# A change to a kernel

A Trainium2 kernel in Tile. Each change is traced through the code before it is run; then its result is given, and at the end why.

## The inputs

From the reference program:

~~~python
D_MODEL = 2048
BATCH = 1
SEQ = 256
DEPTH = 2
GRID_W = 64
N_MEM = 256
EPS = 1e-6
SSM_GROUP = 16
SSM_STATE = 64
SSM_GROUPS = 48
SSM_WIDTH = SSM_GROUPS * SSM_GROUP
DN_HEADS = 6
DN_HEAD_DIM = 128
DN_WIDTH = DN_HEADS * DN_HEAD_DIM
DN_CONV = 5
DN_CHUNK = 64
ATT_HEADS = 8
ATT_KV_HEADS = 2
ATT_HEAD_DIM = 128
ATT_WIDTH = ATT_HEADS * ATT_HEAD_DIM
ATT_KV_WIDTH = ATT_KV_HEADS * ATT_HEAD_DIM
ATT_BLOCK = 128
ROPE_THETA = 10000.0
MEM_HEADS = 4
MEM_HEAD_DIM = 128
MEM_WIDTH = MEM_HEADS * MEM_HEAD_DIM
N_BRANCH = 4
BRANCH_WIDTHS = (SSM_WIDTH, DN_WIDTH, ATT_WIDTH, MEM_WIDTH)
BRANCH_OFFSETS = (0, SSM_WIDTH, SSM_WIDTH + DN_WIDTH, SSM_WIDTH + DN_WIDTH + ATT_WIDTH)
BRANCH_TOTAL = SSM_WIDTH + DN_WIDTH + ATT_WIDTH + MEM_WIDTH
IN_SPLITS = (
    SSM_WIDTH, SSM_WIDTH,
    DN_WIDTH, DN_WIDTH, DN_WIDTH, 2 * DN_HEADS, 2 * DN_HEADS, DN_WIDTH,
    ATT_WIDTH, ATT_KV_WIDTH, ATT_KV_WIDTH, ATT_WIDTH,
    MEM_WIDTH, MEM_WIDTH,
    N_BRANCH * D_MODEL,
)
~~~

The reference program's inputs, by name, type and shape:

~~~text
x: float32 [1, 256, 2048]
mem: float32 [1, 256, 2048]
norm_g: float32 [2, 2048]
w_in: float32 [2, 2048, 16408]
ssm_a_re: float32 [2, 2, 48, 64]
ssm_a_im: float32 [2, 2, 48, 64]
ssm_log_step: float32 [2, 2, 48]
ssm_b_re: float32 [2, 2, 48, 64, 16]
ssm_b_im: float32 [2, 2, 48, 64, 16]
ssm_c_re: float32 [2, 2, 48, 16, 64]
ssm_c_im: float32 [2, 2, 48, 16, 64]
ssm_d: float32 [2, 768]
ssm_w_glu: float32 [2, 768, 768]
ssm_b_glu: float32 [2, 768]
dn_conv: float32 [2, 2304, 5]
dn_a_log: float32 [2, 2, 6]
dn_dt_bias: float32 [2, 2, 6]
dn_norm_g: float32 [2, 128]
attn_q_norm: float32 [2, 128]
attn_k_norm: float32 [2, 128]
mem_norm_g: float32 [2, 2048]
w_mem_kv: float32 [2, 2048, 1024]
w_branch: float32 [2, 3072, 2048]
w_out: float32 [2, 2048, 2048]
final_norm_g: float32 [2048]
~~~

## The kernel

This version passes the check below. Parts that the changes do not touch are left out, as marked.

~~~python
import math
from contextlib import ExitStack
import numpy as np
import concourse.bass as bass
import concourse.tile as tile
from concourse import mybir
F32 = mybir.dt.float32
F32R = mybir.dt.float32r
AF = mybir.ActivationFunctionType
ALU = mybir.AluOpType
AX = mybir.AxisListType
AP = bass.AP
PSUM = bass.MemoryType.PSUM
DRAM = bass.MemoryType.DRAM
D_MODEL = 2048
# ... lines 16 to 19 left out
G_SSM, N_SSM, P_SSM = 48, 64, 16
SSM_W = 768
DN_H = 6
# ... lines 23 to 25 left out
HD = 128
KT = D_MODEL // 128
NT = SEQ // 128
CW = 1024
# ... lines 30 to 51 left out
BR_W = {"A": 768, "B": 768, "C": 1024, "M": 512}
BR_IX = {"A": 0, "B": 1, "C": 2, "M": 3}
class Unit:
    def __init__(self, kind, name, src, nk, layer, idx=0, br=None):
        self.kind, self.name, self.src, self.nk = kind, name, src, nk
        self.layer, self.idx, self.br = layer, idx, br
# ... lines 58 to 64 stand in the diff
    def add(kind, name, src, n=1, **kw):
        w = {"T": 256, "N": 512, "D": 128}[kind]
        for i in range(n // w):
            U.append(Unit(kind, name, (src[0], src[1] + i * w), KT, layer, i, **kw))
# ... lines 69 to 79 left out
        elif w in ("d0", "d1", "d2"):
# ... lines 81 to 90 left out
        elif w in ("zm", "zc", "zb", "za"):
# ... lines 92 to 110 left out
    for layer in range(DEPTH):
# ... lines 112 to 133 left out
        def put(name, v, p0=0):
            o, n = SMALL[name]
            out[l, p0:p0 + v.shape[0], o:o + n] = v
# ... lines 137 to 141 left out
        cw = inp["dn_conv"][l].reshape(3, DN_H, HD, 5)
# ... lines 143 to 152 left out
        st = np.broadcast_to(inp["ssm_log_step"][l][:, None, :], (2, N_SSM, G_SSM)).reshape(128, G_SSM)
# ... lines 154 to 162 left out
    def put(name, v):
        o, n = CONSTS[name]
        out[:, o:o + n] = v
# ... lines 166 to 181 left out
    def put(self, *tiles):
        self.free += tiles
class Meter:
    def __init__(self, eng, load, name, per, fixed):
        self._e, self._load, self._name, self._per, self._fixed = eng, load, name, per, fixed
    def __getattr__(self, name):
# ... lines 188 to 192 left out
            return f(*args, **kw)
# ... lines 194 to 199 stand in the diff
        self.ready, self.count, self.acts = set(), {}, {}
        self.fibers, self.deferred, self.tick_no, self.rank = [], [], 0, 0
        self.load = {"V": 0.0, "S": 0.0}
        self.V = Meter(tc.nc.vector, self.load, "V", 1.04e-3, 0.06)
        self.S = Meter(tc.nc.scalar, self.load, "S", 0.84e-3, 0.19)
        self.G, self.PE = tc.nc.gpsimd, tc.nc.tensor
# ... lines 206 to 214 left out
        self.banks = Bank([self.psb.tile([128, 512], F32, name=f"bank{i}") for i in range(4)])
        self.scr = Bank([t(f"scr{i}", [128, 512]) for i in range(NSCR)])
        st = t("stat", [128, 4, 8])
        self.stat = Bank([st[:, i] for i in range(4)])
        self.xm = t("xm", [128, NT * D_MODEL])
        self.gt = t("gt", [128, 2, 512])
# ... lines 221 to 223 left out
        self.nss, self.mss = (k[:, i, 0:4, :].rearrange("p i t -> p t i") for i in range(2))
        (self.ns, self.nr), (self.ms, self.mr) = ((k[:, i, 4, :], k[:, i, 5, :]) for i in range(2))
        self.x1 = [self.dram.tile([SEQ, D_MODEL], F32, name=f"x{i}") for i in range(1, DEPTH)]
        self.oTd = {br: self.dram.tile([BR_W[br], SEQ], F32, name=f"oT{br}") for br in "ABCM"}
        self.gd = {br: self.dram.tile([4, 128, NT, 512], F32, name=f"gates{br}") for br in "AB"}
    def slot(self, tag, name, shape, dt=F32):
        return self.const.tile(shape, dt, tag=tag, name=name)
    def act_tiles(self, i, name):
        a = self.slot(f"act{i}0", name + "0", [128, 8, 2, 256], F32R)
        return [a[:, 0:4], a[:, 4:8]] + [self.slot(f"act{i}{j}", f"{name}{j}", [128, 4, 2, 256], F32R) for j in (2, 3)]
    def spawn(self, gen, rank=None):
        self.fibers.append([self.tick_no, gen, self.rank if rank is None else rank])
        self.fibers.sort(key=lambda f: f[2])
    def wait(self, key):
        while key not in self.ready:
            yield 1
    def take(self, bank, n):
        while len(bank.free) < n:
            yield 1
        out, bank.free = bank.free[:n], bank.free[n:]
        return out
    def get(self, bank):
        return (yield from self.take(bank, 1))[0]
# ... lines 247 to 249 left out
        out, bank.free = bank.free[:n], bank.free[n:]
        return out
    def tick(self):
        self.tick_no += 1
        for e in self.load:
# ... lines 255 to 261 stand in the diff
                break
# ... lines 263 to 268 left out
    def need(self, key):
        guard = 0
        while key not in self.ready:
            self.tick()
            guard += 1
            assert guard < 100000, f"never ready: {key}"
    def stream_setup(self):
        self.queue, self.units = [], []
        for layer in range(DEPTH):
# ... lines 278 to 297 left out
            lo = self.lop.tile([128, CW], F32R, tag="lo", name="lo")
# ... lines 299 to 302 left out
    def run_unit(self, u, act, nt=NT):
        nc = self.nc
        acc = self.psa.tile([128, 2, 512], F32, tag="acc", name="acc")
        k = 0
        for j in range(u.nch):
            n = u.ch0 + j
            self.pump_split(n + self.AHEAD)
            self.pump_raw(n + self.AHEAD + 2)
            hi, lo = self.split.pop(n)
# ... lines 312 to 319 stand in the diff
                    wh, wl = hi[:, c:c + 512], lo[:, c:c + 512]
                    for t in range(2):
                        xh, xl = act[k // 4][:, k % 4, 0, t * 128:(t + 1) * 128], act[k // 4][:, k % 4, 1, t * 128:(t + 1) * 128]
                        o = acc[:, t, :]
                        nc.tensor.matmul(o, xh, wh, start=fl["start"], stop=False)
                        nc.tensor.matmul(o, xh, wl, start=False, stop=False)
                        nc.tensor.matmul(o, xl, wh, start=False, stop=fl["stop"])
                else:
                    xh, xl = act[k // 4][:, k % 4, 0, :], act[k // 4][:, k % 4, 1, :]
                    for t in range(u.cols // 128):
                        wh, wl = hi[:, c + t * 128:c + (t + 1) * 128], lo[:, c + t * 128:c + (t + 1) * 128]
                        o = acc[:, t, 0:256]
                        nc.tensor.matmul(o, wh, xh, start=fl["start"], stop=False)
# ... lines 333 to 338 stand in the diff
        if scale is None:
            self.S.activation(out=hi, in_=src, func=AF.Copy)
            self.V.tensor_tensor(out=lo, in0=src, in1=hi.bitcast(F32), op=ALU.subtract)
# ... lines 342 to 345 left out
    def T(self, out, in_):
        p = in_.shape[0]
        self.nc.tensor.transpose(out=out, in_=in_, identity=self.ident[0:p, 0:p])
# ... lines 349 to 361 left out
    def sm(self, l, name):
        o, n = SMALL[name]
        return self.small_t[:, o:o + n]
# ... lines 365 to 370 left out
    def sum_squares(self, ss, tok, t, i):
        s = yield from self.get(self.scr)
        self.S.activation(out=s, in_=tok[:, t, i * 512:(i + 1) * 512], func=AF.Square, accum_out=ss[:, t, i:i + 1])
        self.scr.put(s)
    def norm_scale(self, tok, stats):
# ... lines 376 to 387 stand in the diff
                for t in range(NT):
                    self.T(bank[:, i * 256 + t * 128:i * 256 + (t + 1) * 128], tok[:, t, (k + i) * 128:(k + i + 1) * 128])
            for i in range(2):
                s = g if isinstance(g, float) else g[:, k + i:k + i + 1]
# ... lines 392 to 411 stand in the diff
        sc = yield from self.get(self.banks)
# ... lines 413 to 419 left out
        st = yield from self.get(self.stat)
        self.V.tensor_reduce(out=st[:, 0:2], in_=sc.rearrange("p (t k) -> p t k", t=2), axis=AX.X, op=ALU.max, negate=True)
# ... lines 422 to 431 left out
        self.V.reciprocal(out=st[:, 6:8], in_=st[:, 4:6])
# ... lines 433 to 457 left out
        self.S.activation(out=o[:, 0:256], in_=ob[:, 0:256], func=AF.Copy, scale=0.5)
# ... lines 459 to 462 left out
    def done(self, key):
        self.count[key] = self.count.get(key, 0) - 1
        if self.count[key] <= 0:
            self.ready.add(key)
    def expect(self, key, n):
        self.count[key] = n
    def mem_fiber(self, l):
        yield from self.wait(("mq", l))
# ... lines 471 to 479 left out
    def att_fiber(self, l):
        nc = self.nc
        V = self.V
        yield from self.wait(("akv", l))
# ... lines 484 to 500 left out
        for t in range(NT):
            for i, (c, w) in enumerate(((0, 512), (512, 512), (1024, 256))):
# ... lines 503 to 506 left out
                self.scr.put(s)
# ... lines 508 to 515 stand in the diff
        V.tensor_scalar(out=self.att_s, in0=self.att_r[:, :, 0:ATT_H], scalar1=HD ** -0.5, scalar2=None, op0=ALU.mult)
        for t in range(NT):
            for i, (c, w, g) in enumerate(((0, 512, 0), (512, 512, 0), (1024, 256, 1))):
# ... lines 519 to 557 left out
    def dn_setup(self):
# ... lines 559 to 561 left out
        self.UA = [t(f"UA{i}", [128, 2, 2, 384]) for i in range(2)]
        self.gcol = t("gcol", [128, NT, 128])
        self.dnst = [t(f"dnst{i}", [128, 16]) for i in range(2)]
        self.dng = t("dng", [128, 4])
        self.Rd = self.dram.tile([2, DN_H, 4, SEQ], F32, name="Rd")
# ... lines 567 to 578 stand in the diff
        S.activation(out=e[0:64, 0:256], in_=e[0:64, 0:256], func=AF.Exp, scale=-1.0)
        S.activation(out=e[0:64, 0:256], in_=e[0:64, 0:256], func=AF.Ln, bias=self.onec[0:64])
        S.activation(out=self.dng[0:64, 0:1], in_=self.sm(l, "a_log")[0:64], func=AF.Exp)
        V.tensor_scalar(out=gb[64:128, 0:256], in0=gb[64:128, 0:256], scalar1=1.0, scalar2=-0.5, op0=ALU.add, op1=ALU.mult)
        V.scalar_tensor_tensor(out=z[0:64, 0:256], in0=z[0:64, 0:256], scalar=0.0, in1=e[0:64, 0:256], op0=ALU.max, op1=ALU.add)
        V.tensor_scalar(out=z[0:64, 0:256], in0=z[0:64, 0:256], scalar1=self.dng[0:64, 0:1], scalar2=-1.0, op0=ALU.mult, op1=ALU.mult)
        yield 0
        one = e[:, 256:512]
        V.memset(one, 1.0)
        R = self.Rb.rearrange("p a b c -> p (a b) c")
        V.memset(R[0:64], 0.0)
        for a in range(4):
            w = 256 - 64 * a
            V.tensor_tensor_scan(out=R[0:6, a, 64 * a:256], data0=one[0:6, 0:w], data1=z[0:6, 64 * a:256],
                                 initial=0.0, op0=ALU.mult, op1=ALU.add)
            w = 64 * a + 64
            V.tensor_tensor_scan(out=R[32:38, a, 0:w][:, ::-1], data0=one[32:38, 0:w], data1=z[32:38, 0:w][:, ::-1],
                                 initial=0.0, op0=ALU.mult, op1=ALU.add)
        yield 0
        for a in range(4):
            V.tensor_copy(out=gb[0:64, 64 * a:64 * a + 64], in_=R[0:64, a, 64 * a:64 * a + 64])
        for d in range(2):
            nc.gpsimd.dma_start(out=self.Rd[d], in_=R[32 * d:32 * d + DN_H])
        V.tensor_scalar(out=self.dng[:, 1:2], in0=self.sm(l, "dn_g"), scalar1=-0.5, scalar2=None, op0=ALU.mult)
        self.scr.put(z)
        self.scr.put(e)
        yield 1
        bank = yield from self.get(self.banks)
        for t in range(NT):
            self.T(bank[:, t * 128:(t + 1) * 128], gb[:, t * 128:(t + 1) * 128])
        self.scr.put(gb)
        yield 1
        S.activation(out=self.gcol, in_=bank[:, 0:256].rearrange("p (t r) -> p t r", t=2), func=AF.Copy)
        self.banks.put(bank)
        self.ready.add(("dab", l))
# ... lines 614 to 626 stand in the diff
                d = q - 2
                a, b = max(0, -d), 256 - max(0, d)
                V.scalar_tensor_tensor(out=c[:, a:b], in0=x[:, a + d:b + d], scalar=w[:, q:q + 1], in1=c[:, a:b],
                                       op0=ALU.mult, op1=ALU.add)
# ... lines 631 to 652 stand in the diff
                vts = [k1[:, 1280 + 256 * i:1536 + 256 * i].rearrange("p (t d) -> p t d", t=2) for i in range(2)]
            for i in range(2):
                h = 2 * g + i
                st, vt, UA = self.dnst[i], vts[i], self.UA[i]
# ... lines 657 to 731 left out
            for i in range(2):
                for q in range(4):
                    nc.sync.dma_start(out=T1[i][32 * q:32 * q + 32, :, 32 * q:32 * q + 32],
# ... lines 735 to 798 stand in the diff
        yield 1
        bank = yield from self.get(self.banks)
# ... lines 801 to 816 stand in the diff
        bank = yield from self.get(self.banks)
        for t, terms in enumerate((((0, 0, 0), (1, 0, 2), (1, 1, 3)), ((0, 1, 0), (0, 2, 1), (1, 2, 3)))):
            for n, (d, b, x) in enumerate(terms):
# ... lines 820 to 823 left out
        V.tensor_scalar(out=st[:, 0:2], in0=st[:, 0:2], scalar1=4.0 * EPS * HD, scalar2=None, op0=ALU.mult)
        V.scalar_tensor_tensor(out=st[:, 12:14], in0=st[:, 12:14], scalar=1.0 / HD, in1=st[:, 0:2], op0=ALU.mult, op1=ALU.add)
        G.tensor_tensor(out=st[:, 12:14], in0=st[:, 12:14], in1=self.mhalf.to_broadcast([128, 2]), op=ALU.pow)
        yield 1
        on = w_
        for t in range(NT):
            S.activation(out=on[:, t * 128:(t + 1) * 128], in_=bank[:, t * 128:(t + 1) * 128], func=AF.Copy,
                         scale=st[:, 12 + t:13 + t])
        self.banks.put(bank)
        yield 1
        bank = yield from self.get(self.banks)
        for t in range(NT):
            self.T(bank[:, t * 128:(t + 1) * 128], on[:, t * 128:(t + 1) * 128])
        yield 1
        S.activation(out=on[:, 256:512], in_=bank[:, 0:256], func=AF.Copy, scale=self.dng[:, 1:2])
# ... lines 839 to 844 stand in the diff
        self.Ud = self.dram.tile([SSM_W, 8, 32], F32, name="Ud")
        self.Kd = self.dram.tile([12, 128, 352], F32, name="Kd")
        self.Wd = self.dram.tile([128, 2, G_SSM, 128], F32, name="Wd")
        self.Cd = self.dram.tile([12, 128, 2, 512], F32, name="Cd")
        self.Bd = self.dram.tile([12, 128, 2, 512], F32, name="Bd")
# ... lines 850 to 855 left out
    def evac_u(self, u, acc, l):
        for i in range(2):
            self.S.activation(out=self.gt[:, i, 0:256].rearrange("p (j c) -> p j c", j=8),
                              in_=acc[:, i, 0:256].rearrange("p (c j) -> p j c", j=8), func=AF.Copy)
        self.nc.scalar.dma_start(out=self.Ud[u.idx * 256:(u.idx + 1) * 256].rearrange("(m p) j c -> p m (j c)", p=128),
# ... lines 861 to 871 stand in the diff
        lam8 = self.lam8
        P, T1, T2, *PW = yield from self.take(self.scr, 5)
        E = lambda i: P[:, 48 * i:48 * i + 48]
# ... lines 875 to 877 left out
        tt = lambda o, a, b, op: V.tensor_tensor(out=o, in0=a, in1=b, op=op)
        S.activation(out=lst, in_=lst, func=AF.Exp)
# ... lines 880 to 882 left out
        S.activation(out=mag, in_=mag, func=AF.Exp)
        V.tensor_scalar(out=k, in0=th, scalar1=1.0 / (2.0 * math.pi), scalar2=12582912.0, op0=ALU.mult, op1=ALU.add)
        V.tensor_scalar(out=k, in0=k, scalar1=12582912.0, scalar2=None, op0=ALU.subtract)
# ... lines 886 to 888 left out
        for n, cc in enumerate((c1, c2, c3)):
            V.scalar_tensor_tensor(out=r, in0=k, scalar=-cc, in1=th if n == 0 else r, op0=ALU.mult, op1=ALU.add)
        V.tensor_scalar(out=r, in0=r, scalar1=-3.1415925, scalar2=3.1415925, op0=ALU.max, op1=ALU.min)
        S.activation(out=sh, in_=r, func=AF.Sin, scale=0.5)
        S.activation(out=r, in_=r, func=AF.Sin)
# ... lines 894 to 897 left out
        V.tensor_scalar(out=sh, in0=sh, scalar1=-2.0, scalar2=1.0, op0=ALU.mult, op1=ALU.add)
# ... lines 899 to 919 left out
        S.activation(out=lam8[:, 1, :], in_=pw[1][:, 8, :], func=AF.Copy, scale=-1.0)
        nr, den, x1, x2, cr, ci = E(3), E(4), E(5), E(6), E(7), E(8)
        V.tensor_scalar(out=nr, in0=pw[0][:, 1, :], scalar1=-1.0, scalar2=None, op0=ALU.add)
# ... lines 923 to 926 left out
        V.reciprocal(out=den, in_=den)
# ... lines 928 to 936 left out
        for hf in range(2):
# ... lines 938 to 953 left out
        dd = P[:, 0:192].rearrange("p (b o) -> p b o", o=16)
        nc.scalar.dma_start(out=P[:, 0:192], in_=par[:, 144:336])
# ... lines 956 to 1045 stand in the diff
        ut = self.slot(f"act{aux}2", "s5u", [128, G_SSM, 32])
        for j in range(8):
            nc.sync.dma_start(out=ut[16 * j:16 * j + 16], in_=self.Ud[:, j, :].rearrange("(g i) c -> i g c", i=16))
        V.memset(Sx[:, :, :, 0:1], 0.0)
        def chunk_sums(blocks):
            for b in blocks:
                gs = slice(4 * b, 4 * b + 4)
# ... lines 1053 to 1078 left out
        yield from self.wait(("sums", l))
        t = yield from self.get(self.scr)
        v = [t[:, 96 * i:96 * i + 96].rearrange("p (r g) -> p r g", r=2) for i in range(2)]
        tt = lambda o, a, b, op: V.tensor_tensor(out=o, in0=a, in1=b, op=op)
# ... lines 1083 to 1130 left out
        yield from self.wait(("yo", l))
# ... lines 1132 to 1136 left out
        sy = self.slot(f"act{aux}0", "sy", [128, 6, 2, 256], F32R)
        nc.sync.dma_start(out=Y, in_=self.Yd.rearrange("(m p) j c -> p m (j c)", p=128))
        V.tensor_scalar(out=self.hbg, in0=self.sm(l, "b_glu"), scalar1=0.5, scalar2=None, op0=ALU.mult)
        yield 2
        for m in range(0, 6, 2):
# ... lines 1142 to 1149 left out
            self.hi_lo(sy[:, m:m + 2, 0, :], sy[:, m:m + 2, 1, :], Y[:, m:m + 2, :], 0.5)
            yield 0
# ... lines 1152 to 1161 stand in the diff
        for i in range(2):
            m = 2 * u.idx + i
            S.activation(out=s[:, i * 256:(i + 1) * 256], in_=acc[:, i, 0:256], func=AF.Tanh, scale=0.5, bias=self.hbg[:, m:m + 1])
        y = self.sY[:, 2 * u.idx:2 * u.idx + 2, :].rearrange("p m c -> p (m c)")
        V.scalar_tensor_tensor(out=s, in0=s, scalar=1.0, in1=y, op0=ALU.add, op1=ALU.mult)
# ... lines 1167 to 1175 left out
        self.S.activation(out=s, in_=z, func=AF.Tanh, scale=0.5)
        self.V.scalar_tensor_tensor(out=s, in0=s, scalar=1.0, in1=z, op0=ALU.add, op1=ALU.mult)
        self.V.tensor_tensor(out=s, in0=s, in1=o, op=ALU.mult)
        self.hi_lo(self.y[:, 2 * u.idx:2 * u.idx + 2, 0, :], self.y[:, 2 * u.idx:2 * u.idx + 2, 1, :], s)
    def tok_tile(self, ap):
        return ap.rearrange("p (t d) -> p t d", t=NT)
    def load_mem(self, l, tok, queue):
# ... lines 1183 to 1196 stand in the diff
            if u.name in ("km", "vm"):
                key = ("memT", l)
            elif u.name == "prod":
                key = ("y" + u.br, l)
# ... lines 1201 to 1216 stand in the diff
            if u.name == "prod" and u.br in self.gd:
# ... lines 1218 to 1225 stand in the diff
        if u.idx == 0:
            self.kmT = self.slot("kv0", "kmT", [128, MEM_H, 2, 256], F32R)
# ... lines 1228 to 1246 left out
        self.S.activation(out=self.cq[:, :, u.idx * 512:(u.idx + 1) * 512], in_=acc, func=AF.Copy)
    def evac_akv(self, u, acc, l):
        self.S.activation(out=self.cq[:, :, 1024:1536], in_=acc, func=AF.Copy)
# ... lines 1250 to 1261 stand in the diff
        if u.br in self.gd:
            self.nc.scalar.dma_start(out=self.gd[u.br][u.idx], in_=self.gt)
    def evac_prod(self, u, acc, l):
        V = self.V
        m = self.merged[:, :, u.idx * 512:(u.idx + 1) * 512]
        stored = u.br in self.gd
        for t in range(NT) if stored else (slice(0, NT),):
            g = u.gate[t] if stored else self.gt
            o = m if u.br == "M" else g
            V.scalar_tensor_tensor(out=o, in0=g, scalar=1.0, in1=acc[:, t], op0=ALU.add, op1=ALU.mult)
            if u.br != "M":
# ... lines 1273 to 1284 stand in the diff
                    if l + 1 < DEPTH:
# ... lines 1286 to 1288 left out
                    if l + 1 < DEPTH:
                        tok = self.slot("y", "memtok", [128, NT * D_MODEL])
# ... lines 1291 to 1295 left out
    def evac_out(self, u, acc, l):
        x = self.x_new[:, :, u.idx * 512:(u.idx + 1) * 512]
        self.V.tensor_tensor(out=x, in0=x, in1=acc, op=ALU.add)
        if l + 1 < DEPTH:
            self.nc.gpsimd.dma_start(out=self.x1[l].rearrange("(t p) d -> p t d", p=128)[:, :, u.idx * 512:(u.idx + 1) * 512], in_=x)
        def fiber():
            for t in range(NT):
                yield from self.sum_squares(self.nss, self.x_new, t, u.idx)
# ... lines 1304 to 1310 stand in the diff
        self.spawn(fiber())
    def finish(self):
        V = self.V
        V.tensor_reduce(out=self.ns, in_=self.nss, axis=AX.X, op=ALU.add)
# ... lines 1315 to 1358 left out
~~~

## The check

Each version is built for the chip and then run in the instruction-level simulator with its race detector on. The run must end, and the outputs must be finite and agree with the reference within bounds. A version can fail by a data race, a semaphore race, a deadlock, NaN or inf, wrong values, a read of memory that it has not written, or a refusal by the build. The simulator fills memory that was never written with NaN and refuses most reads of bytes that still belong to an earlier tile. Tile gives a tile its slot at its first write; tiles of one tag take their slots in the order in which the code first writes them, while other ready work may be reordered; a deadlock over slots is found when the kernel is built.

## Change 1, to the kernel above

~~~diff
--- before.py
+++ after.py
@@ -58,7 +58,7 @@
         self.kpc = {"T": 4, "N": 2, "D": 8}[kind]
         self.cols = {"T": 256, "N": 512, "D": 128}[kind]
         self.nch = -(-nk // self.kpc)
-ORDER = ("dab d0 u mem mq aq akv gB0123 d1 gA01 zm gpM0123 d2 gA23 zc gpC0123 zb pB0123 glu za pA0123 out",
+ORDER = ("dab d0 u mem mq aq akv gB0123 gA0 d1 zm gpM0123 zc gpC0123 d2 gA123 zb pB0123 glu za pA0123 out",
          "mem dab d0 u mq aq akv gB01 d1 gB23 zm gpM0123 d2 zc gpC0123 gA0123 zb pB0123 glu za pA0123 out")
 def layer_units(layer):
     U = []
@@ -194,6 +194,7 @@
         return call
 class Builder:
     SPARE = {"V": 1.45, "S": 1.6}
+    EVAC = {"dqkv": 3.4, "zm": 1.8, "zc": 1.8, "zb": 1.8, "za": 1.8, "prod": 2.2, "out": 1.1, "mq": 0.7, "km": 0.7, "vm": 1.2}
     AHEAD = 2
     def __init__(self, ctx, tc, a, out):
         self.tc, self.nc, self.a, self.out = tc, tc.nc, a, out
@@ -255,7 +256,9 @@
             self.load[e] = max(0.0, self.load[e] - self.SPARE[e])
         todo, self.deferred = self.deferred, []
         for f in todo:
+            v = self.load["V"]
             f()
+            self.load["V"] = v
         while max(self.load.values()) < 1.2:
             f = next((f for f in self.fibers if f[0] <= self.tick_no), None)
             if f is None:
@@ -312,8 +315,8 @@
             for kk in range(u.kpc):
                 if k >= u.nk:
                     break
-                if u.name == "out" and u.idx == 0 and k % 4 == 0:
-                    self.need(("mT", u.layer, k // 4))
+                if k % 4 == 0:
+                    self.need(u.key + (k // 4,))
                 fl = dict(start=k == 0, stop=k == u.nk - 1)
                 c = kk * u.cols
                 if u.kind == "N":
@@ -333,6 +336,7 @@
                         nc.tensor.matmul(o, wh, xl, start=False, stop=False)
                         nc.tensor.matmul(o, wl, xh, start=False, stop=fl["stop"])
                 k += 1
+            self.load["V"] += self.EVAC.get(u.name, 0.0) / u.nch
             self.tick()
         return acc
     def hi_lo(self, hi, lo, src, scale=None):
@@ -376,12 +380,15 @@
         ss, s, r = stats
         self.V.tensor_reduce(out=s, in_=ss, axis=AX.X, op=ALU.add)
         self.rsqrt(r, s, 1.0 / D_MODEL)
-        for t in range(NT):
-            for q in range(2):
-                x = tok[:, t, q * 1024:(q + 1) * 1024]
-                self.V.tensor_scalar(out=x, in0=x, scalar1=r[:, t:t + 1], scalar2=None, op0=ALU.mult)
-                yield 0
-    def to_act(self, act, tok, g, ks, wait=1):
+        for q in range(4):
+            for t in range(NT):
+                x = tok[:, t, q * 512:(q + 1) * 512]
+                if t:
+                    self.V.tensor_scalar(out=x, in0=x, scalar1=r[:, t:t + 1], scalar2=None, op0=ALU.mult)
+                else:
+                    self.S.activation(out=x, in_=x, func=AF.Copy, scale=r[:, t:t + 1])
+            yield 0
+    def to_act(self, act, tok, g, ks, key, wait=1):
         for k in ks:
             bank = yield from self.get(self.banks)
             for i in range(2):
@@ -392,20 +399,24 @@
                 a = act[(k + i) // 4][:, (k + i) % 4]
                 self.hi_lo(a[:, 0, :], a[:, 1, :], bank[:, i * 256:(i + 1) * 256], s)
             self.banks.put(bank)
-            if wait and k % 4 == 2:
-                yield wait
-    def load_norm(self, src, tok, g, act, stats, key, queue):
+            if k % 4 == 2:
+                self.ready.add(key + (k // 4,))
+                if wait:
+                    yield wait
+    def load_norm(self, src, tok, g, act, stats, key, queues):
         v = src.rearrange("(t p) d -> p t d", p=128)
-        for i in range(4):
-            queue.dma_start(out=tok[:, :, i * 512:(i + 1) * 512], in_=v[:, :, i * 512:(i + 1) * 512])
+        for t in range(NT):
+            for i, q in enumerate(queues):
+                w = D_MODEL // len(queues)
+                q.dma_start(out=tok[:, t, i * w:(i + 1) * w], in_=v[:, t, i * w:(i + 1) * w])
         yield 0
-        for i in range(4):
-            for t in range(NT):
+        for t in range(NT):
+            for i in range(4):
                 yield from self.sum_squares(stats[0], tok, t, i)
-            yield 0
+                yield 0
         yield from self.norm_scale(tok, stats)
         self.acts[key] = act = self.act_tiles(act, key[0])
-        yield from self.to_act(act, tok, g, range(0, KT, 2))
+        yield from self.to_act(act, tok, g, range(0, KT, 2), key)
         self.ready.add(key)
     def attend(self, qT, kT, v, oT, scale, key):
         nc = self.nc
@@ -508,8 +519,7 @@
                 yield 0
         self.rsqrt(self.att_r, ss, 1.0 / HD)
         yield 0
-        for key in ("kvm", "prep"):
-            yield from self.wait((key, l))
+        yield from self.wait(("kvm", l))
         kv = self.slot(f"act{aux}0", "ckv", [128, 4, 2, 256], F32R)
         ckT, avs = kv[:, 0:2], kv[:, 2:4]
         cqT = self.slot("y", "cqT", [128, 8, 2, 256], F32R)
@@ -567,12 +577,13 @@
         self.Sd = [self.dram.tile([4, 2, 4, 32, 32], F32, name=f"Sd{i}") for i in range(2)]
         self.Xd = [self.dram.tile([4, 2, 4, 32, 32], F32, name=f"Xd{i}") for i in range(2)]
     def evac_dab(self, u, acc, l):
-        self.spawn(self.dab_fiber(acc, l))
-    def dab_fiber(self, acc, l):
+        self.S.activation(out=self.gcol, in_=acc[:, 0, 0:256].rearrange("p (t r) -> p t r", t=2), func=AF.Copy)
+        self.spawn(self.dab_fiber(l))
+    def dab_fiber(self, l):
         nc = self.nc
         V, S = self.V, self.S
         z, e, gb = yield from self.take(self.scr, 3)
-        src = acc[:, 0, 0:256]
+        src = self.gcol.rearrange("p t r -> p (t r)")
         S.activation(out=gb[64:128, 0:256], in_=src[64:128], func=AF.Tanh, scale=0.5)
         S.activation(out=z[0:64, 0:256], in_=src[0:64], func=AF.Identity, bias=self.sm(l, "dt")[0:64])
         S.activation(out=e[0:64, 0:256], in_=z[0:64, 0:256], func=AF.Abs)
@@ -614,13 +625,13 @@
         self.expect(("B", l), DN_H)
     def evac_dqkv(self, u, acc, l):
         V = self.V
-        for i in range(2):
+        def tile(i):
             j = 2 * u.idx + i
             h, t = divmod(j, 3)
             o = 5 * j
             w = self.sm(l, "conv")[:, o:o + 5]
             x = acc[:, i, 0:256]
-            s = self.gt[:, i, :]
+            s = self.gt[:, 0, :]
             c = s[:, 0:256]
             self.S.activation(out=c, in_=x, func=AF.Copy, scale=w[:, 2:3])
             for q in (0, 1, 3, 4):
@@ -631,22 +642,23 @@
             self.S.activation(out=s[:, 256:512], in_=c, func=AF.Tanh, scale=0.5)
             V.scalar_tensor_tensor(out=self.hT[:, (h % 2) * 3 + t, :], in0=s[:, 256:512], scalar=1.0, in1=c,
                                    op0=ALU.add, op1=ALU.mult)
-        if u.idx % 3 == 2:
-            self.ready.add(("h", l, u.idx // 3))
+            if i == 0:
+                self.deferred.append(lambda: tile(1))
+            elif u.idx % 3 == 2:
+                self.ready.add(("h", l, u.idx // 3))
+        tile(0)
     def dn_fiber(self, l):
         nc = self.nc
         V, S, G, PE = self.V, self.S, self.G, self.PE
         yield from self.wait(("dab", l))
-        if l:
-            yield from self.wait(("prep", l))
+        yield from self.wait(("prep", l))
         for g in range(DN_H // 2):
             yield from self.wait(("h", l, g))
             hT = self.hT
             if g == 0:
                 yield from self.wait(("M", l))
-                k0 = self.slot("kv0", "dnz", [128, 4, 512])
+                k0 = self.slot("kv0", "dnz", [128, 2, 512])
                 T1 = [k0[:, i].rearrange("p (m c) -> p m c", m=4) for i in range(2)]
-                V1, V2 = (k0[:, 2 + i].rearrange("p (m c) -> p m c", m=4) for i in range(2))
                 G.memset(k0, 0.0)
                 k1 = self.slot("kv1", "dnx", [128, 2048])
                 X, tmp = k1[0:32, 0:1024], k1[0:32, 1024:1024 + 256]
@@ -735,64 +747,51 @@
                                 in_=self.Xd[g % 2][q, i].rearrange("m i j -> i m j"))
             yield 2
             for i in range(2):
-                h = 2 * g + i
-                yield from self.dn_head(l, h, self.UA[i], T1[i], V1, V2, vts[i], self.dnst[i])
-    def dn_head(self, l, h, UA, T1, V1, V2, vt, st):
+                self.spawn(self.dn_head(l, 2 * g + i, self.UA[i], T1[i], vts[i], self.dnst[i]))
+            yield from self.wait(("dnh", l, 2 * g))
+            yield from self.wait(("dnh", l, 2 * g + 1))
+    def dn_head(self, l, h, UA, T1, vt, st):
         nc = self.nc
         V, S, G, PE = self.V, self.S, self.G, self.PE
         N = UA[:, 1]
         m4 = lambda x: x.rearrange("p (m c) -> p m c", m=4)
-        blk = lambda d, r, n, c, w: N[r:r + n, d, :].rearrange("p (b c) -> p b c", b=3)[:, 0:3:2, c:c + w]
-        for r in (0, 64):
-            G.tensor_copy(out=V1[r:r + 32, 0:2, r + 32:r + 64], in_=blk(0, r, 32, r + 32, 32))
-            G.tensor_copy(out=V1[r + 32:r + 64, 2:4, r:r + 32], in_=blk(1, r + 32, 32, r, 32))
-        G.tensor_copy(out=V2[0:64, 0:2, 64:128], in_=blk(0, 0, 64, 64, 64))
-        G.tensor_copy(out=V2[64:128, 2:4, 0:64], in_=blk(1, 64, 64, 0, 64))
-        lo = T1
-        up_, zt_, u2_, l2_ = yield from self.take(self.scr, 4)
-        up, zt = m4(up_), m4(zt_)
-        V.transpose(out=up_, in_=lo.rearrange("p m c -> p (m c)"))
-        yield 1
-        for lev in range(2):
-            P = [(up if m < 2 else lo)[:, m, :] for m in range(4)]
-            T = [(lo if m < 2 else up)[:, m, :] for m in range(4)]
-            Vm = (V1, V2)[lev]
+        up_, lo_, w_ = yield from self.take(self.scr, 3)
+        up, lo, w = m4(up_), m4(lo_), m4(w_)
+        V.transpose(out=up_, in_=T1.rearrange("p m c -> p (m c)"))
+        S.activation(out=lo, in_=T1, func=AF.Copy)
+        yield 1
+        for n in (32, 64):
+            blocks = [(m, r, r + n) if m < 2 else (m, r + n, r) for m in range(4) for r in range(0, 128, 2 * n)]
             bank = yield from self.get(self.banks)
-            for m in range(4):
-                PE.matmul(bank[:, m * 128:(m + 1) * 128], Vm[:, m, :], T[m], start=True, stop=True)
+            for m, s, t in blocks:
+                c = 256 * (m % 2) + t
+                PE.matmul(bank[t:t + n, (m % 2) * n:(m % 2 + 1) * n], N[s:s + n, m // 2, c:c + n],
+                          (lo if m < 2 else up)[s:s + n, m, s:s + n], start=True, stop=True, tile_position=(s, t))
             yield 1
-            S.activation(out=zt_, in_=bank, func=AF.Copy)
+            z = w_[:, 0:2 * n]
+            S.activation(out=z, in_=bank[:, 0:2 * n], func=AF.Copy)
             self.banks.put(bank)
             yield 1
-            if lev == 0:
-                for w in range(2):
-                    bank = yield from self.get(self.banks)
-                    for m in range(4):
-                        a, b = (zt[:, m, :], P[m]) if (m < 2) == (w == 0) else (P[m], zt[:, m, :])
-                        PE.matmul(bank[:, m * 128:(m + 1) * 128], a, b, start=True, stop=True)
-                    yield 1
-                    src = (up, lo)[w].rearrange("p m c -> p (m c)")
-                    V.tensor_tensor(out=(u2_, l2_)[w], in0=src, in1=bank, op=ALU.add)
-                    self.banks.put(bank)
-                up, lo = m4(u2_), m4(l2_)
-                yield 1
-            else:
-                bank = yield from self.get(self.banks)
-                for m in range(4):
-                    PE.matmul(bank[:, m * 128:(m + 1) * 128], zt[:, m, :], P[m], start=True, stop=True)
-                yield 1
-                pf_ = up_
-                V.tensor_tensor(out=pf_[:, 0:256], in0=u2_[:, 0:256], in1=bank[:, 0:256], op=ALU.add)
-                V.tensor_tensor(out=pf_[:, 256:512], in0=l2_[:, 256:512], in1=bank[:, 256:512], op=ALU.add)
-                self.banks.put(bank)
-                self.scr.put(zt_)
-        pf = m4(pf_)
-        yield 1
-        w_, r_ = u2_, l2_
-        w = m4(w_)
+            bank = yield from self.get(self.banks)
+            for m, s, t in blocks:
+                zb = z[t:t + n, (m % 2) * n:(m % 2 + 1) * n]
+                p = (up if m < 2 else lo)[t:t + n, m, t:t + n]
+                PE.matmul(bank[s:s + n, m * n:(m + 1) * n], zb, p, start=True, stop=True, tile_position=(t, s))
+                if n == 32:
+                    PE.matmul(bank[t:t + n, m * n:(m + 1) * n], p, zb, start=True, stop=True, tile_position=(t, t))
+            yield 1
+            bm = bank[:, 0:4 * n].rearrange("p (m c) -> p m c", m=4)
+            for r in range(0, 128, 2 * n):
+                ms = (slice(0, 4), slice(0, 4)) if n == 32 else (slice(0, 2), slice(2, 4))
+                S.activation(out=up[r:r + n, ms[0], r + n:r + 2 * n], in_=bm[r:r + n, ms[0]], func=AF.Copy)
+                V.tensor_copy(out=lo[r + n:r + 2 * n, ms[1], r:r + n], in_=bm[r + n:r + 2 * n, ms[1]])
+            self.banks.put(bank)
+            yield 1
+        pf = [(up if m < 2 else lo)[:, m, :] for m in range(4)]
+        r_ = up_[:, 256:512]
         bank = yield from self.get(self.banks)
-        PE.matmul(bank[:, 0:128], pf[:, 0, :], vt[:, 0, :], start=True, stop=True)
-        PE.matmul(bank[:, 128:256], pf[:, 3, :], vt[:, 1, :], start=True, stop=True)
+        PE.matmul(bank[:, 0:128], pf[0], vt[:, 0, :], start=True, stop=True)
+        PE.matmul(bank[:, 128:256], pf[3], vt[:, 1, :], start=True, stop=True)
         yield 1
         S.activation(out=w[:, 0:4:3, :], in_=bank[:, 0:256].rearrange("p (m c) -> p m c", m=2), func=AF.Copy)
         self.banks.put(bank)
@@ -801,16 +800,15 @@
         PE.matmul(bank[:, 0:128], N[:, 1, 128:256], w[:, 3, :], start=True, stop=True)
         PE.matmul(bank[:, 128:256], N[:, 0, 128:256], w[:, 0, :], start=True, stop=True)
         yield 1
-        V.tensor_tensor(out=r_[:, 0:256], in0=vt.rearrange("p t d -> p (t d)"), in1=bank[:, 0:256], op=ALU.add)
+        V.tensor_tensor(out=r_, in0=vt.rearrange("p t d -> p (t d)"), in1=bank[:, 0:256], op=ALU.add)
         self.banks.put(bank)
         yield 1
         bank = yield from self.get(self.banks)
-        PE.matmul(bank[:, 0:128], pf[:, 1, :], r_[:, 128:256], start=True, stop=True)
-        PE.matmul(bank[:, 128:256], pf[:, 2, :], r_[:, 0:128], start=True, stop=True)
-        self.scr.put(pf_)
+        PE.matmul(bank[:, 0:128], pf[1], r_[:, 128:256], start=True, stop=True)
+        PE.matmul(bank[:, 128:256], pf[2], r_[:, 0:128], start=True, stop=True)
         yield 1
         S.activation(out=w[:, 1:3, :], in_=bank[:, 0:256].rearrange("p (m c) -> p m c", m=2), func=AF.Copy)
-        self.scr.put(r_)
+        self.scr.put(up_, lo_)
         self.banks.put(bank)
         yield 1
         A = UA[:, 0]
@@ -839,6 +837,7 @@
         self.banks.put(bank)
         nc.scalar.dma_start(out=self.oTd["B"][h * HD:(h + 1) * HD, :], in_=on[:, 256:512])
         self.scr.put(w_)
+        self.ready.add(("dnh", l, h))
         self.done(("B", l))
     def s5_setup(self):
         self.hbg = self.t("hbg", [128, 6])
@@ -861,11 +860,11 @@
                                  in_=self.gt[:, :, 0:256])
         if u.idx == 2:
             self.ready.add(("u", l))
-    def s5_prep(self, l, room):
+    def s5_prep(self, l):
         nc = self.nc
         V, S, G, PE = self.V, self.S, self.G, self.PE
         par = self.a["s5"][l]
-        u0, u1 = room
+        u0, u1 = (x.rearrange("p a b c -> p (a b c)") for x in self.UA)
         Bb = [u0[:, 768 * i:768 * (i + 1)].rearrange("p (g i) -> p g i", i=16) for i in range(2)]
         LB, LC = ([u1[:, 768 * j + 384 * i:768 * j + 384 * (i + 1)] for i in range(2)] for j in range(2))
         q8 = lambda x: x.rearrange("p (q g) -> p q g", q=8)
@@ -956,90 +955,92 @@
         four = lambda x: x.rearrange("p (g q i) -> p g q i", g=4, q=8)
         row = lambda x, gs: x[:, gs].rearrange("p g (q i) -> p g q i", q=1).to_broadcast([128, 4, 8, 16])
         tab = lambda x, gs: q8(x)[:, :, gs].rearrange("p q (g i) -> p g q i", i=1).to_broadcast([128, 4, 8, 16])
-        def sums():
-            for b in range(12):
-                gs = slice(4 * b, 4 * b + 4)
-                bb, lb = [row(x, gs) for x in Bb], [tab(x, gs) for x in LB]
-                *o, t, w = yield from self.take(self.scr, 4)
+        def sums(o, b):
+            for hf in range(2):
+                bank = yield from self.get(self.banks)
+                for q in range(4):
+                    g = 2 * hf + q // 2
+                    self.T(bank[:, q * 128:(q + 1) * 128], o[q % 2][:, g * 128:(g + 1) * 128])
+                yield 1
+                w = yield from self.get(self.scr)
+                S.activation(out=w, in_=bank, func=AF.Copy)
+                nc.scalar.dma_start(out=self.Bd[b][:, hf], in_=w)
+                self.banks.put(bank)
+                self.scr.put(w)
+            self.scr.put(*o)
+            self.done(("prep", l))
+        def kernels(ct, cw, bm, b):
+            for i in range(2):
+                nc.sync.dma_start(out=self.Cd[b][:, i], in_=ct[i])
+            bank = yield from self.get(self.banks)
+            for i in range(2):
+                for g in range(4):
+                    PE.matmul(bank[32 * g:32 * g + 32, 0:128], bm[:, i, g].rearrange("p d i -> p (d i)"),
+                              ct[i][:, g * 128:(g + 1) * 128], start=i == 0, stop=i == 1, tile_position=(0, 32 * g))
+            yield 1
+            S.activation(out=cw[:, 400:512], in_=bank[:, 16:128], func=AF.Copy)
+            tt(cw[:, 384:400], bank[:, 0:16], dd[:, b], ALU.add)
+            self.banks.put(bank)
+            self.scr.put(*ct)
+            yield 1
+            nc.sync.dma_start(out=self.Kd[b][:, 112:240], in_=cw[:, 384:512])
+            self.scr.put(cw)
+            self.done(("kernels", l))
+            self.done(("prep", l))
+        self.expect(("prep", l), 24)
+        self.expect(("kernels", l), 12)
+        for b in range(12):
+            gs = slice(4 * b, 4 * b + 4)
+            *o, t, cw = yield from self.take(self.scr, 4)
+            nc.sync.dma_start(out=cw[:, 0:128].rearrange("p (r c) -> p r c", r=2),
+                              in_=par[:, 1872:3408].rearrange("p (r c) -> p r c", r=2)[:, :, 64 * b:64 * b + 64])
+            bm = cw[:, 128:384].rearrange("p (r g d i) -> p r g d i", r=2, g=4, d=2)
+            G.memset(cw[:, 128:384], 0.0)
+            bb, lb = [row(x, gs) for x in Bb], [tab(x, gs) for x in LB]
+            for i in range(2):
+                tt(four(o[i]), bb[0], lb[i], ALU.mult)
+                yield 0
+                tt(four(t), bb[1], lb[1 - i], ALU.mult)
+                yield 0
+                tt(o[i], o[i], t, ALU.add if i else ALU.subtract)
+                yield 0
+            for d in range(2):
                 for i in range(2):
-                    tt(four(o[i]), bb[0], lb[i], ALU.mult)
-                    yield 0
-                    tt(four(t), bb[1], lb[1 - i], ALU.mult)
-                    yield 0
-                    tt(o[i], o[i], t, ALU.add if i else ALU.subtract)
-                    yield 0
+                    S.activation(out=bm[64 * d:64 * d + 64, i, :, d, :], in_=Bb[i][64 * d:64 * d + 64, gs], func=AF.Copy)
+            yield 1
+            self.spawn(sums(o, b))
+            ct = yield from self.take(self.scr, 2)
+            cc = [cw[:, 64 * i:64 * i + 64].rearrange("p (g q i) -> p g q i", g=4, q=1).to_broadcast([128, 4, 8, 16])
+                  for i in range(2)]
+            lc = [tab(x, gs) for x in LC]
+            for i in range(2):
+                tt(four(ct[i]), cc[0], lc[i], ALU.mult)
+                yield 0
+                tt(four(t), cc[1], lc[1 - i], ALU.mult)
+                yield 0
+                if i == 0:
+                    tt(ct[0], ct[0], t, ALU.subtract)
+                else:
+                    V.scalar_tensor_tensor(out=ct[1], in0=ct[1], scalar=-1.0, in1=t, op0=ALU.mult, op1=ALU.subtract)
+                yield 0
+            self.scr.put(t)
+            yield 1
+            self.spawn(kernels(ct, cw, bm, b))
+        yield from self.wait(("kernels", l))
+        self.scr.put(P)
+        yield 1
+        for d in range(2):
+            off = self.Kd.offset + d * 16 * 352 + (7 + 7 * d) * 16
+            for j in range(8):
+                nc.sync.dma_start(out=self.Wd[16 * j:16 * j + 16, d],
+                                  in_=AP(self.Kd.tensor, off - 16 * j, [[352, 16], [32 * 352, G_SSM], [1, 128]]))
                 yield 1
-                W = (t, w)
-                for hf in range(2):
-                    bank = yield from self.get(self.banks)
-                    for q in range(4):
-                        g = 2 * hf + q // 2
-                        self.T(bank[:, q * 128:(q + 1) * 128], o[q % 2][:, g * 128:(g + 1) * 128])
-                    yield 1
-                    S.activation(out=W[hf], in_=bank, func=AF.Copy)
-                    nc.scalar.dma_start(out=self.Bd[b][:, hf], in_=W[hf])
-                    self.banks.put(bank)
-                self.scr.put(*o, t, w)
-            self.done(("prep", l))
-        def kernels():
-            for b in range(12):
-                gs = slice(4 * b, 4 * b + 4)
-                *ct, t, cw = yield from self.take(self.scr, 4)
-                nc.sync.dma_start(out=cw[:, 0:128].rearrange("p (r c) -> p r c", r=2),
-                                  in_=par[:, 1872:3408].rearrange("p (r c) -> p r c", r=2)[:, :, 64 * b:64 * b + 64])
-                bm = cw[:, 128:384].rearrange("p (r g d i) -> p r g d i", r=2, g=4, d=2)
-                G.memset(cw[:, 128:384], 0.0)
-                for d in range(2):
-                    for i in range(2):
-                        S.activation(out=bm[64 * d:64 * d + 64, i, :, d, :], in_=Bb[i][64 * d:64 * d + 64, gs], func=AF.Copy)
-                yield 2
-                cc = [cw[:, 64 * i:64 * i + 64].rearrange("p (g q i) -> p g q i", g=4, q=1).to_broadcast([128, 4, 8, 16])
-                      for i in range(2)]
-                lc = [tab(x, gs) for x in LC]
-                for i in range(2):
-                    tt(four(ct[i]), cc[0], lc[i], ALU.mult)
-                    yield 0
-                    tt(four(t), cc[1], lc[1 - i], ALU.mult)
-                    yield 0
-                    if i == 0:
-                        tt(ct[0], ct[0], t, ALU.subtract)
-                    else:
-                        V.scalar_tensor_tensor(out=ct[1], in0=ct[1], scalar=-1.0, in1=t, op0=ALU.mult, op1=ALU.subtract)
-                    yield 0
-                yield 1
-                for i in range(2):
-                    nc.sync.dma_start(out=self.Cd[b][:, i], in_=ct[i])
-                bank = yield from self.get(self.banks)
-                for i in range(2):
-                    for g in range(4):
-                        PE.matmul(bank[32 * g:32 * g + 32, 0:128], bm[:, i, g].rearrange("p d i -> p (d i)"),
-                                  ct[i][:, g * 128:(g + 1) * 128], start=i == 0, stop=i == 1, tile_position=(0, 32 * g))
-                yield 1
-                S.activation(out=cw[:, 400:512], in_=bank[:, 16:128], func=AF.Copy)
-                tt(cw[:, 384:400], bank[:, 0:16], dd[:, b], ALU.add)
-                self.banks.put(bank)
-                yield 1
-                nc.sync.dma_start(out=self.Kd[b][:, 112:240], in_=cw[:, 384:512])
-                self.scr.put(*ct, t, cw)
-                yield 1
-            self.scr.put(P)
-            self.done(("prep", l))
-            yield 1
-            for d in range(2):
-                off = self.Kd.offset + d * 16 * 352 + (7 + 7 * d) * 16
-                for j in range(8):
-                    nc.sync.dma_start(out=self.Wd[16 * j:16 * j + 16, d],
-                                      in_=AP(self.Kd.tensor, off - 16 * j, [[352, 16], [32 * 352, G_SSM], [1, 128]]))
-                    yield 1
-        self.expect(("prep", l), 2)
-        self.spawn(sums())
-        self.spawn(kernels())
     def s5_fiber(self, l):
         nc = self.nc
         V, S, PE = self.V, self.S, self.PE
         aux = 1 - l % 2
         yield from self.wait(("u", l))
-        yield from self.wait(("M", l))
+        yield from self.wait(("pM", l))
         yield from self.wait(("C", l))
         yield from self.wait(("prep", l))
         Sx = self.slot(f"act{aux}0", "s5s", [128, 2, G_SSM, 33])
@@ -1152,10 +1153,10 @@
         self.sY = Y
         self.acts[("sy", l)] = [sy[:, 0:4], sy[:, 4:6]]
         self.expect(("A", l), 3)
-        self.ready.add(("sy", l))
+        self.ready |= {("sy", l, 0), ("sy", l, 1)}
         if l + 1 < DEPTH:
             yield from self.wait(("B", l))
-            self.spawn(self.s5_prep(l + 1, [x.rearrange("p a b c -> p (a b c)") for x in self.UA]), 6)
+            self.spawn(self.s5_prep(l + 1), 6)
     def evac_glu(self, u, acc, l):
         S, V = self.S, self.V
         s, o = self.gt[:, 0, :], self.gt[:, 1, :]
@@ -1183,14 +1184,14 @@
         if l == 0:
             yield from self.wait(("xT", 0))
         yield from self.load_norm(self.a["mem"], self.tok_tile(tok), self.sm(l, "mem_g"), 1 - l % 2,
-                                  (self.mss, self.ms, self.mr), ("memT", l), queue)
+                                  (self.mss, self.ms, self.mr), ("memT", l), (queue,))
     def layer(self, l):
         self.merged = self.x_new = self.tok_tile(self.xm)
         if l == 0:
-            self.spawn(self.load_norm(self.a["x"], self.merged, self.sm(0, "norm_g"), 0, (self.nss, self.ns, self.nr), ("xT", 0), self.nc.sync))
+            self.spawn(self.load_norm(self.a["x"], self.merged, self.sm(0, "norm_g"), 0, (self.nss, self.ns, self.nr), ("xT", 0),
+                                      (self.nc.sync, self.nc.scalar)))
             self.spawn(self.load_mem(0, self.xm, self.nc.scalar))
-            room = self.slot("y", "prep", [128, 2, 1536])
-            self.spawn(self.s5_prep(0, [room[:, i] for i in range(2)]), 1)
+            self.spawn(self.s5_prep(0), 1)
         for f, rank in ((self.mem_fiber, 2), (self.dn_fiber, 3), (self.att_fiber, 4), (self.s5_fiber, 5)):
             self.spawn(f(l), rank)
         for u in self.units[l]:
@@ -1201,16 +1202,17 @@
             elif u.name == "glu":
                 key = ("sy", l)
             elif u.name == "out":
-                key = ("mT", l, 0)
+                key = ("mT", l)
             else:
                 key = ("xT", l)
-            self.need(key)
-            if u.name == "zm":
-                self.need(("C", l))
+            u.key = key
+            if u.name == "prod" and u.br == "M":
+                self.need(("cqT", l))
             if u.name == "dqkv" and u.idx % 3 == 0 and u.idx:
                 self.need(("hfree", l, u.idx // 3 - 1))
+            if u.name[0] == "z" and u.idx == 0:
+                self.need((u.br, l))
             if u.name[0] == "z":
-                self.need((u.br, l))
                 self.deferred.append(lambda u=u: self.nc.sync.dma_start(
                     out=self.gt[:, 1, :].rearrange("p (t q) -> p t q", t=2),
                     in_=self.oTd[u.br][u.idx * 256:(u.idx + 1) * 256, :].rearrange("(t p) q -> p t q", p=128)))
@@ -1218,8 +1220,8 @@
                 u.gate = self.take_now(self.scr, 2)
                 for t in range(NT):
                     self.nc.sync.dma_start(out=u.gate[t], in_=self.gd[u.br][u.idx][:, t, :])
-            act = self.acts[key]
-            acc = self.run_unit(u, act)
+            self.need(key + (0,))
+            acc = self.run_unit(u, self.acts[key])
             f = getattr(self, "evac_" + u.name)
             self.deferred.append(lambda f=f, u=u, acc=acc: f(u, acc, l))
     def evac_km(self, u, acc, l):
@@ -1250,12 +1252,15 @@
         self.ready.add(("akv", l))
     def evac_zm(self, u, acc, l):
         if u.name == "zm" and u.idx == 0:
+            self.y = self.slot(f"act{1 - l % 2}2", "ym", [128, 4, 2, 256], F32R)
+            self.acts[("yM", l)] = [self.y]
+        elif u.name == "zc" and u.idx == 0:
             self.y = self.slot("y", "y", [128, 8, 2, 256], F32R)
-            for br in "ABCM":
+            for br in "ABC":
                 self.acts[("y" + br, l)] = [self.y[:, 0:4], self.y[:, 4:8]]
         self.zgate(u, acc, u.br)
-        if (u.idx + 1) * 256 == BR_W[u.br]:
-            self.ready.add(("y" + u.br, l))
+        if u.idx % 2 or (u.idx + 1) * 256 == BR_W[u.br]:
+            self.ready.add(("y" + u.br, l, u.idx // 2))
     evac_zc = evac_za = evac_zb = evac_zm
     def evac_gate(self, u, acc, l):
         self.S.activation(out=self.gt, in_=acc, func=AF.Tanh, scale=0.5)
@@ -1273,12 +1278,13 @@
                 V.tensor_tensor(out=m[:, t], in0=m[:, t], in1=g, op=ALU.add)
         if stored:
             self.scr.put(*u.gate)
+        if u.br == "M" and u.idx == 3:
+            self.ready.add(("pM", l))
         if u.br == "A":
             if u.idx == 0:
-                self.acts[("mT", l, 0)] = self.act_tiles(1 - l % 2, "mT")
+                self.acts[("mT", l)] = self.act_tiles(1 - l % 2, "mT")
             def fiber():
-                yield from self.to_act(self.acts[("mT", l, 0)], self.merged, 0.5, range(4 * u.idx, 4 * u.idx + 4, 2))
-                self.ready.add(("mT", l, u.idx))
+                yield from self.to_act(self.acts[("mT", l)], self.merged, 0.5, range(4 * u.idx, 4 * u.idx + 4, 2), ("mT", l))
                 if u.idx == 3:
                     xo = self.a["x"] if l == 0 else self.x1[l - 1]
                     v = xo.rearrange("(t p) d -> p t d", p=128)
@@ -1304,7 +1310,7 @@
             if u.idx == 3 and l + 1 < DEPTH:
                 yield from self.norm_scale(self.x_new, (self.nss, self.ns, self.nr))
                 self.acts[("xT", l + 1)] = act = self.act_tiles(1 - l % 2, "xT")
-                yield from self.to_act(act, self.x_new, self.sm(l + 1, "norm_g"), range(0, KT, 2))
+                yield from self.to_act(act, self.x_new, self.sm(l + 1, "norm_g"), range(0, KT, 2), ("xT", l + 1))
                 self.ready.add(("xT", l + 1))
             elif u.idx == 3:
                 yield from self.finish()
~~~

### Trace

1. Hunks in order.
- `ORDER[0]`: gate, z and d units resequenced.
- `EVAC`, `tick`, `load["V"] +=`: bookkeeping of issue order only.
- `run_unit`, `to_act`, `layer`, `evac_zm`, `evac_prod`, `evac_out`, `s5_fiber`: readiness keys per four k-tiles; new key `pM`, new `need` on `cqT`; `ym` in tag `act{aux}2`.
- `norm_scale`, `load_norm`: 512-wide scaling split over ScalarE and VectorE; x loaded on two queues.
- `att_fiber`: `prep` wait dropped.
- `evac_dab`: `acc` copied to `gcol` first.
- `evac_dqkv`: second half deferred, both halves use `gt[:, 0]`.
- `dn_fiber`: always waits on `prep`; the `dnz` tile in `kv0` shrinks; two heads run as fibers.
- `dn_head`: 32- and 64-wide tiled matmuls into one `bank`; three `scr` tiles.
- `s5_prep`: works in `UA`; per-block fibers, counters 24 and 12.

2. Keys. `to_act` with `ks = 0,2,...,14` adds `key + (k // 4,)` at k=2,6,10,14, giving 0..3, each after both pairs are issued. For `mT`, `range(4*idx, 4*idx+4, 2)` gives `idx`. For y: M (512 wide) sets `(yM,l,0)` at idx 1; C sets 0 and 1; A and B (768) set 0 at idx 1 and 1 at idx 2. `sy` sets 0 and 1 for six k-tiles. All match `need(u.key + (k // 4,))`. The new `need(("cqT", l))` has no `ready.add` in the diff; the rest of `att_fiber` is left out, so this point stays open.

3. Slots. `ym` takes `act{aux}2` after `memT` and `mqT`: the readers `km` and `vm` come before `zm` in both orders, and the M heads, which read `mqT`, are done at `need((u.br, l))` for `zm` idx 0. `ut` takes the same tag only after `wait(("pM", l))`, set at the last M product. Tag `y` now goes `cqT`, then `y` at `zc` idx 0, behind `need((u.br, l))` with C done. The dropped `prep` wait in `att_fiber` guarded `room` in tag `y`, and `room` is gone. `UA` is written by `s5_prep(0)`; `dn_fiber` waits on `prep`, which needs all 24 `done` calls, all issued after the last read of `Bb`, `LB`, `LC`.

4. `norm_scale` and `load_norm`. Two queues: w=1024, t=0,1 cover all 4096 columns. One queue: w=2048. `scale=r[:, t:t+1]` is a per-partition pointer, legal on ScalarE. q=0..3 times t=0,1 scales every column once.

5. `evac_dab` and `evac_dqkv`. `gcol` is fully written before the three reads of `src`, and the later `S.activation(out=self.gcol, in_=bank...)` follows them. `tile(1)` runs one tick after `tile(0)`, on `gt[:, 0]` only, so the `oTd` load of a following `zm` into `gt[:, 1]` does not touch it. `("h", ...)` is set after `tile(1)`. The depth of `psa` is left out.

6. `dn_head`, first bank, n=32. Blocks (m,s,t): (0,0,32), (0,64,96), (1,0,32), (1,64,96), (2,32,0), (2,96,64), (3,32,0), (3,96,64). Output is `bank[t:t+32]` with `tile_position=(s, t)`. Quadrant 1 is written only from row tile 0, quadrant 3 from row tile 64, quadrant 0 from row tile 32, quadrant 2 from row tile 96. Columns 0:64 are written on all 128 partitions, so `z` reads written data. Each quadrant has one row tile. The N column `256*(m%2)+t` equals the old `blk` blocks 0 and 2 at offset t.

7. Second bank, n=32. Each block issues two matmuls with operands on partitions t: one to `bank[s:s+n]` at `(t, s)`, one to `bank[t:t+n]` at `(t, t)`.
- m=0, r=0: row tile 32 writes quadrants 0 and 1, columns 0:32.
- m=1, r=0: row tile 32, quadrants 0 and 1, columns 32:64.
- m=1, r=64: row tile 96, quadrants 2 and 3, columns 32:64.
- m=2, r=0: s=32, t=0: row tile 0 writes quadrants 1 and 0, columns 64:96.
- m=2, r=64: row tile 64 writes quadrants 3 and 2, columns 64:96.

Are row tiles 32 and 0 kept apart in quadrants 0 and 1? The issue sequence is m=1 r=0 (two matmuls), m=1 r=64 (two), m=2 r=0. No data dependency links them: `z`, `up` and `lo` are all complete before the loop, and the `yield 1` comes after it. Tile gives two TensorE instructions queue order only. The Trainium skill, "TensorE: Matmul & The Clock Gate", states that matmuls in distinct row groups run concurrently, starting about 4 ns apart; start and end in program order does not exclude overlap. The Trainium skill, "PSUM — Partial Sum Buffer", states that two TensorE writes from different row tiles of one tiling mode into one bank and quadrant raise the collision error at four or more fp32 columns, and that software must synchronise them. Here there are 32 columns each. The same holds for row tiles 96 and 64 in quadrants 2 and 3, and m=1 r=64 and m=2 r=64 are again only two matmuls apart. This is an unordered PSUM bank conflict, present in every head.

8. n=64. First bank: (s=0,t=64) for m<2 and (s=64,t=0) for m>=2, so row tile 0 writes partitions 64:128 and row tile 64 writes 0:64. Second bank: row 64 writes 0:64 in columns 0:128, row 0 writes 64:128 in columns 128:256. The reads `bm[0:64, 0:2]` and `bm[64:128, 2:4]` are exactly those regions. Quadrants stay disjoint per row tile.

9. Values in `dn_head`. The old `Z = V^T T` had its only non-zero block at rows t, columns s, equal to `N[s,t]^T T[s,s]`, as now. The old sums put `Z^T P` at (s,t) and `P^T Z` at (t,s), onto zeros from `G.memset(k0, 0.0)`, so a copy gives the same result. `r_ = up_[:, 256:512]` overwrites `up` m=2,3, and `pf[2]`, `pf[3]` come from `lo`. Every matmul has `start=True, stop=True` among those of `dn_head` that the diff prints, so no accumulation of theirs is lost to cleared bits. The ScalarE and VectorE reads of `bm` are two engines on one tile, which Tile serialises. `T1`, `UA` and `vts` are reused only after both `dnh` keys.

10. `s5_prep`. Per block, `o` goes to `sums`, `ct` and `cw` to `kernels`, `t` returns inline. `bm` is copied before `kernels` is spawned. b=0 and b=11 read `par` columns 0:64 and 704:768 of each half. `P`, which holds `dd`, is released after `("kernels", l)`, and the `Wd` gathers follow all twelve `Kd` stores. `NSCR` is left out, so a shortage of `scr` with two heads holding six tiles cannot be summed.

11. Weighing. Keys, slots, coverage and arithmetic close on printed lines. `cqT` and `NSCR` rest on omitted lines and would stop the build if wrong, but nothing printed shows that. The one fault that printed lines do show is step 7: different row tiles writing the same bank and quadrant with no wait, certain for the first head of layer 0. The forecast is a PSUM bank conflict reported as a data race.

Verdict before the run: it fails with a data race (chance of passing: 17 in 100).

### Result

The version failed with a data race.

~~~text
PsumBankConflict: PSUM bank conflict (core 0): PE WRITE(bank1_76) and the earlier PE WRITE(bank1_76) both use PSUM bank 5, partitions 32-63, and nothing orders them: the earlier instruction is PE instruction #2872 and engine PE is only synchronized with PE instructions through #2824. PSUM collision: two Tensor Engine matmuls from different row tiles (stationary operands at SBUF partitions 32 and 0, tiling mode 32x32) write the same PSUM bank quadrant (partitions 32-63 and 32-63) without ordering. The PE array runs different row tiles of one tiling mode concurrently; on trn2 this is NRT error 1004 (PSUM_COLLISION) at 4 or more fp32 columns per matmul and silently wrong sums at 1-2 columns.
Prior Instruction I-4894 :  PE Matmult out=[dt.float32@bank1_76_set+16416:[[512, 32], [1, 32]]] in=[dt.float32@scr0_79_set+16416:[[512, 32], [1, 32]], dt.float32@scr8_87_set+16544:[[512, 32], [1, 32]]] start_tensor_calc=True stop_tensor_calc=True tile_size=(32, 32) tile_position=(32, 32) 
Current Instruction I-4897 :  PE Matmult out=[dt.float32@bank1_76_set+16448:[[512, 32], [1, 32]]] in=[dt.float32@scr7_86_set+256:[[512, 32], [1, 32]], dt.float32@scr0_79_set:[[512, 32], [1, 32]]] start_tensor_calc=True stop_tensor_calc=True tile_size=(32, 32) tile_position=(0, 32) 
~~~

## Trying a fix

Step 7 found it: in `dn_head` with n=32, prior I-4894 at `tile_position=(32, 32)` is m=1 and current I-4897 at (0, 32) is m=2, both writing `bank1_76` partitions 32-63. A repair must put a wait or another bank between the m<2 and m>=2 groups.

~~~diff
--- before.py
+++ after.py
@@ -773,19 +773,24 @@
             self.banks.put(bank)
             yield 1
-            bank = yield from self.get(self.banks)
-            for m, s, t in blocks:
-                zb = z[t:t + n, (m % 2) * n:(m % 2 + 1) * n]
-                p = (up if m < 2 else lo)[t:t + n, m, t:t + n]
-                PE.matmul(bank[s:s + n, m * n:(m + 1) * n], zb, p, start=True, stop=True, tile_position=(t, s))
-                if n == 32:
-                    PE.matmul(bank[t:t + n, m * n:(m + 1) * n], p, zb, start=True, stop=True, tile_position=(t, t))
-            yield 1
-            bm = bank[:, 0:4 * n].rearrange("p (m c) -> p m c", m=4)
-            for r in range(0, 128, 2 * n):
-                ms = (slice(0, 4), slice(0, 4)) if n == 32 else (slice(0, 2), slice(2, 4))
-                S.activation(out=up[r:r + n, ms[0], r + n:r + 2 * n], in_=bm[r:r + n, ms[0]], func=AF.Copy)
-                V.tensor_copy(out=lo[r + n:r + 2 * n, ms[1], r:r + n], in_=bm[r + n:r + 2 * n, ms[1]])
-            self.banks.put(bank)
-            yield 1
+            for a in range(2):
+                bank = yield from self.get(self.banks)
+                for m, s, t in blocks:
+                    if m // 2 != a:
+                        continue
+                    zb = z[t:t + n, (m % 2) * n:(m % 2 + 1) * n]
+                    p = (up if m < 2 else lo)[t:t + n, m, t:t + n]
+                    PE.matmul(bank[s:s + n, m * n:(m + 1) * n], zb, p, start=True, stop=True, tile_position=(t, s))
+                    if n == 32:
+                        PE.matmul(bank[t:t + n, m * n:(m + 1) * n], p, zb, start=True, stop=True, tile_position=(t, t))
+                yield 1
+                bm = bank[:, 0:4 * n].rearrange("p (m c) -> p m c", m=4)
+                ms = slice(2 * a, 2 * a + 2)
+                for r in range(0, 128, 2 * n):
+                    if n == 32 or a == 0:
+                        S.activation(out=up[r:r + n, ms, r + n:r + 2 * n], in_=bm[r:r + n, ms], func=AF.Copy)
+                    if n == 32 or a == 1:
+                        V.tensor_copy(out=lo[r + n:r + 2 * n, ms, r:r + n], in_=bm[r + n:r + 2 * n, ms])
+                self.banks.put(bank)
+                yield 1
         pf = [(up if m < 2 else lo)[:, m, :] for m in range(4)]
         r_ = up_[:, 256:512]
~~~

Within each pass a quadrant has one row tile: 32 and 96 for m<2, 0 and 64 for m>=2. A reused bank is written only after its copies, which wait for the earlier matmuls. Each pass holds one bank, so no new hold-and-wait arises. The copies read only columns written in that pass. The extra yields shift fiber order, and a later fault hidden by the first remains the main risk. Chance of passing: 77 in 100.

The patched version passed the check.

The run confirms that the collision is gone and the values agree; the patched version was not run on a chip. The patch cures the fault. Each pass takes a bank of its own, so the second group waits for the copies of the first only where it gets the same bank again. At n=64 the split is not needed: the quadrants were already disjoint, and the forecast's "32 and 96 for m<2, 0 and 64 for m>=2" holds for n=32 only. "A repair must" is too strong: separate banks for the `(t, s)` and `(t, t)` writes also suffice.

## Why change 1 failed

The rule comes from the message and from the Trainium skill, "PSUM — Partial Sum Buffer", which agree: different row tiles of one tiling mode must not write one bank and quadrant unsynchronised, disjoint columns included. These matmuls are wide enough for the chip to raise the collision error, so a chip would be harmed too (not run). Before the change `dn_head` used full 128-row operands, so its matmuls had no separate row tiles to collide.

The trace in hindsight. Step 7 decided it and named the reported pair. Its "again only two matmuls apart" holds: m=2, r=0 issues two between them. These two side statements are wrong, and neither touches the verdict. Step 5 counts three reads of `src`, but `dab_fiber` reads it twice, into `gb` and `z`; the third activation reads `z`. Step 3 puts all 24 `done` calls after the last read of `Bb`, `LB` and `LC`, but nothing holds the calls of earlier blocks back until block 11 has read; the key still comes after the last read, because the `kernels` fiber of block 11 is spawned after it. Steps 2, 5 and 10 left `cqT`, the depth of `psa` and `NSCR` open on left-out lines; the kernel built, and the patched version leaves those lines alone and passed, so all three close for the check. The pair in quadrants 2 and 3 (row tiles 96 and 64) is the same fault, and the patched version does not have it. Step 9's "Every matmul has `start=True, stop=True`" is shown only for the matmuls that the diff prints; the loop over `terms` in `dn_head` has its matmul lines left out. The message does not name the head.

To carry over. When a change packs tiled matmuls with `tile_position` into one PSUM bank, list for each 32-partition quadrant the row tiles that write it; more than one row tile of one tiling mode on a quadrant with no wait or explicit drain between them is a collision, even on disjoint columns.
